# A change to a kernel

A Trainium2 kernel in Tile. Each change is traced through the code before it is run; then its result is given, and at the end why.

## The inputs

From the reference program:

~~~python
D_MODEL = 1024
BATCH = 1
SEQ = 256
DEPTH = 1
DEC_BATCH = 1
DEC_SEQ = 1024
PAST_LEN = 128
HEAD_DIM = 64
A_HEADS = 8
A_KV_HEADS = 2
A_WINDOW = 128
B_GROUPS = ((128, 1), (512, 4), (2048, 16))
B_HEADS_PER_GROUP = 4
B_HEADS = B_HEADS_PER_GROUP * len(B_GROUPS)
N_BIAS_HEADS = A_HEADS + B_HEADS
REL_BUCKETS = 32
REL_MAX_DISTANCE = 1024
D_FF = 4 * D_MODEL
A_Q = A_HEADS * HEAD_DIM
A_KV = A_KV_HEADS * HEAD_DIM
B_W = B_HEADS * HEAD_DIM
B_OUT = B_HEADS_PER_GROUP * HEAD_DIM
IN_COLS = A_Q + 2 * A_KV + 3 * B_W + 2 * D_MODEL
RMS_EPS = 1e-6
NEG_INF = -1e30
kernel_name = 'hybrid_gated_window_dilated_encoder'
_drawn_inputs = setup_inputs
def setup_inputs(seed: int = 0) -> dict:
    key = jax.random.key(seed)
    ks = jax.random.split(key, 14)
    def nrm(k, shape, scale):
        return scale * jax.random.normal(k, shape, jnp.float32)
    return {
        'x_prompt': nrm(ks[0], (BATCH, SEQ, D_MODEL), 1.0),
        'x_sample': nrm(ks[1], (DEC_BATCH, DEC_SEQ, D_MODEL), 1.0),
        'rel_bias': nrm(ks[2], (REL_BUCKETS, N_BIAS_HEADS), 0.5),
        'g_mix': 1.0 + nrm(ks[3], (DEPTH, D_MODEL), 0.05),
        'w_in': nrm(ks[4], (DEPTH, D_MODEL, IN_COLS), D_MODEL ** -0.5),
        'b_gate': nrm(ks[5], (DEPTH, 2 * D_MODEL), 0.1),
        'w_branch_a': nrm(ks[6], (DEPTH, A_Q, D_MODEL), A_Q ** -0.5),
        'w_branch_b': nrm(ks[7], (DEPTH, B_OUT, D_MODEL), B_OUT ** -0.5),
        'w_out': nrm(ks[8], (DEPTH, D_MODEL, D_MODEL), D_MODEL ** -0.5),
        'attn_sink': nrm(ks[9], (DEPTH, A_HEADS), 0.5),
        'g_mlp': 1.0 + nrm(ks[10], (DEPTH, D_MODEL), 0.05),
        'w_up': nrm(ks[11], (DEPTH, D_MODEL, D_FF), D_MODEL ** -0.5),
        'w_down': nrm(ks[12], (DEPTH, D_FF, D_MODEL), D_FF ** -0.5),
        'g_final': 1.0 + nrm(ks[13], (D_MODEL,), 0.05),
    }
def setup_inputs(seed=0):
    import zlib
    import numpy as np
    out = dict(_drawn_inputs(seed))
    spreads = {}
    factors = {'g_mix': 6.058, 'b_gate': 8.0, 'attn_sink': 8.0, 'g_mlp': 4.64}
    for name, (base, spread) in spreads.items():
        noise = np.random.default_rng([zlib.crc32(name.encode()), seed]).standard_normal(out[name].shape)
        drawn = base * np.exp(spread * noise) if base else spread * noise
        out[name] = __import__('jax').numpy.asarray(drawn.astype(out[name].dtype))
    for name, factor in factors.items():
        out[name] = (out[name] * factor).astype(out[name].dtype)
    return out
~~~

## The kernel

This version passes the check below. Parts that the changes do not touch are left out, as marked.

~~~python
from contextlib import ExitStack
import numpy as np
import concourse.bass as bass
import concourse.tile as tile
from concourse import mybir
from concourse._compat import with_exitstack
from concourse.masks import make_identity
F32 = mybir.dt.float32
F32R = mybir.dt.float32r
AF = mybir.ActivationFunctionType
ALU = mybir.AluOpType
P = 128
D = 1024
KC = D // P
# ... lines 15 to 18 left out
HD = 64
# ... lines 20 to 24 left out
BUCKETS, MAXD = 32, 1024
ROW = 2 * HD + 4
# ... lines 27 to 37 left out
HALVES = (slice(0, HD), slice(HD, P))
# ... lines 39 to 41 left out
def _constants():
    half = BUCKETS // 2
    exact = half // 2
    hots = []
    for step, window, same, _, _, length, zero in LINES:
# ... lines 47 to 49 left out
        large = exact + (np.log(np.maximum(n, 1) / exact) / np.log(MAXD / exact) * (half - exact)).astype(np.int32)
        b = np.where(r > 0, half, 0) + np.where(n < exact, n, np.minimum(large, half - 1))
# ... lines 52 to 77 left out
):
# ... lines 79 to 92 left out
    small = ctx.enter_context(tc.tile_pool(name="small", bufs=4))
# ... lines 94 to 96 left out
    def slot(name, shape=(P, D), dt=F32):
        return slots.tile(list(shape), dt, name=name, tag="m", bufs=N_M)
    def wslot(name, shape=(P, D), dt=F32):
        return slots.tile(list(shape), dt, name=name, tag="w", bufs=N_W)
    def qslot(name, shape, dt=F32):
        return narrows[0].tile(list(shape), dt, name=name, tag="q", bufs=N_Q)
    def bank(tag, name=None):
        return psum.tile([P, 512], F32, name=name or tag, tag=tag, bufs={"mm": 3, "sc": 2, "pt": 2, "pv": 1}[tag])
    class Chunk:
# ... lines 106 to 108 left out
        def __getitem__(self, i):
            rows, cols = i
            if cols.start >= NS:
                return self.p[rows, cols.start - NS : cols.stop - NS]
            return self.s[rows, cols]
# ... lines 114 to 116 left out
    class Wide:
# ... lines 118 to 129 left out
        def at(self, k, t0, n, nk=1):
            b = min(t0 // 512, 2)
            per = self.t[b, 0].shape[1]
# ... lines 133 to 135 left out
        def per(self, t0):
            return self.t[min(t0 // 512, 2), 0].shape[1]
    def split(hi, lo, src):
        nc.scalar.activation(hi, src, AF.Copy)
        nc.vector.tensor_tensor(lo, src, hi.bitcast(F32), op=ALU.subtract)
    def mm3(ps, pairs, few=4):
# ... lines 142 to 146 left out
    def run(gen):
        for _ in gen:
            pass
    specs, ready = [], []
    def spec_cols(src, c):
        specs.append((src[:, :, c : c + P], (P, KC, P), wslot))
    for c in PLAIN:
        spec_cols(w_in3, OFF_G + P * c)
    for c in range(0, KC, 4):
        specs.append((w_b3[:, :, P * c : P * c + 4 * P], (P, 2, 4 * P), wslot))
    for c in range(0, KC, 2):
# ... lines 158 to 164 left out
    def fetch():
        src, shape, _ = specs[len(raws)]
        raws.append(wslot("raw", shape))
        nc.sync.dma_start(raws[-1], src)
    def prepare_steps():
# ... lines 170 to 172 left out
        _, shape, make = specs[i]
        hi, lo = make("whi", shape, F32R), make("wlo", shape, F32R)
        ready.append((hi, lo))
        nc.scalar.activation(hi, raws[i], AF.Copy)
# ... lines 177 to 179 left out
        for _ in prepare_steps():
# ... lines 181 to 193 left out
    bg = const.tile([P, 2 * KC], F32, name="bg")
# ... lines 195 to 200 left out
    def copy(out, in_, scale=None):
        flip[0] ^= 1
        if flip[0]:
            nc.scalar.activation(out, in_, AF.Copy, scale=1.0 if scale is None else scale)
        elif scale is None:
# ... lines 206 to 210 left out
    scr_o = [dram.tile([P, AH * HD], F32, name=f"scr_o{t}") for t in range(NT)]
# ... lines 212 to 215 left out
    def toeplitz(i, cols, first, lo):
        a = lines[i][:, :, :]
        n, length, zero = LINES[i][4:]
        return bass.AP(a.tensor, a.offset + length * lo + zero + first, [[n * length - 1, P], [length, 2], [1, cols]])
    def line(which, make):
        h0, n, length, _ = LINES[which][3:]
# ... lines 222 to 227 left out
        ps = bank("pv", "line")
# ... lines 229 to 239 left out
    hp, xn = {}, {}
    def split_steps(hi, lo, src):
        nc.scalar.activation(hi, src, AF.Copy)
        yield
        nc.vector.tensor_tensor(lo, src, hi.bitcast(F32), op=ALU.subtract)
# ... lines 245 to 249 left out
    def steps_of(gen, n):
        for _ in range(n):
            next(gen, None)
# ... lines 253 to 255 left out
    def turn_halves(banks, srcs):
        for k, src in enumerate(srcs):
            for ps, r in zip(banks, HALVES):
                nc.tensor.transpose(ps[:, HD * k : HD * k + HD], src[r, :], ident[r, r])
    def turned(t, tags=("pt", "pt")):
        banks = []
        for h in range(2):
            ps = bank(tags[h], "tr")
            for i in range(4):
                k = 4 * h + i
                nc.tensor.transpose(ps[:, P * i : P * (i + 1)], xn[t][:, P * k : P * (k + 1)], ident)
            banks.append(ps.rearrange("p (i q) -> p i q", i=4))
        del xn[t]
        return banks
    def six(ps, lefts, rights, first, last, mid=None, late=False):
        seq = [x for (lh, ll), (rh, rl) in zip(lefts, rights) for x in ((rl, lh), (rh, ll), (rh, lh))]
# ... lines 272 to 278 left out
    def each(part, sub):
        hi, lo = part
        if sub is None:
            return [(hi[:, k, :], lo[:, k, :]) for k in range(KC)]
        if len(hi.shape) == 4:
            return [(hi[:, sub, k, :], lo[:, sub, k, :]) for k in range(4)]
        return [(hi[:, 4 * sub + k, :], lo[:, 4 * sub + k, :]) for k in range(4)]
    def seven(ps, which, right, sub, first=True, last=True, mid=None):
        six(ps, [left(which, k) for k in range(4)], each(right, sub), first, last, mid)
    def prompt(part, tag="pv", mid=None):
        ps = bank(tag)
        both = ps.rearrange("p (x t) -> p x t", x=2)
        for k, (rh, rl) in enumerate(each(part, None)):
            h = hp[k // 2][:, :, k % 2, :]
            nc.tensor.matmul(both, rh, h, start=k == 0, stop=k == KC - 1, skip_group_check=True)
            nc.tensor.matmul(ps[:, :NP], rl, h[:, 0, :], start=False, stop=k == KC - 1, skip_group_check=True)
            if mid and k == KC // 2 - 1:
                mid()
        return ps
    def right_pair(cols, out, make=wslot, halt=False):
        eng = nc.vector if halt else nc.gpsimd
        raw = [make("raw", (P, KC, P)) for _ in range(2)]
        for i in range(2):
            nc.sync.dma_start(raw[i], cols[i])
# ... lines 303 to 312 left out
        for src, shape in ((raw[0], (P, KC, P)), (ta, (P, 2, 4, P)), (tb, (P, 2, 4, P)), (raw[1], (P, KC, P))):
            out.append((wslot("whi", shape, F32R), wslot("wlo", shape, F32R)))
# ... lines 315 to 319 left out
    scr_qa = [dram.tile([2, 2, HD, T], F32, name=f"scr_qa{c}") for c in range(4)]
    scr_ka = dram.tile([2, 2, HD, T], F32, name="scr_ka")
    scr_qb = [[dram.tile([P, T], F32, name=f"scr_qb{g}{i}") for i in range(2)] for g in range(3)]
    scr_kb = [[dram.tile([P, T], F32, name=f"scr_kb{g}{i}") for i in range(2)] for g in range(3)]
    scr_g = [dram.tile([P, T], F32, name=f"scr_g{c}") for c in range(2 * KC)]
    scr_h = [dram.tile([P, 2, 2, 512], F32, name=f"scr_h{i}") for i in range(2)]
    shared = {}
    def load_unit(u):
# ... lines 328 to 331 left out
        if u % 2 == 0:
            kk = [slot("kk", (P, NS), F32R) for _ in range(2)]
            for i in range(2):
                for r in HALVES:
# ... lines 336 to 339 left out
        for h in range(2):
            for a in range(2):
                nc.sync.dma_start(st["q"][h].s[HALVES[a], :].bitcast(F32), scr_qa[u][a, h, :, :NS])
# ... lines 343 to 350 left out
    def load_prompt(u, st):
        for h in range(2):
            st["q"][h].p = qslot("qp", (P, NP), F32R)
            for a in range(2):
                nc.sync.dma_start(st["q"][h].p[HALVES[a], :].bitcast(F32), scr_qa[u][a, h, :, NS:])
# ... lines 356 to 394 left out
    def attention_b(make):
# ... lines 396 to 423 left out
        def scores(j):
# ... lines 425 to 428 left out
            banks = [bank("sc") for _ in range(2)]
            for b, (g, i, tiles) in enumerate(steps[j]):
                whole, *flat = bias[max(x for x in bias if x <= (j, b))]
                for x, (t, (pieces, W, c0)) in enumerate(tiles):
# ... lines 433 to 435 left out
                    for h in range(2):
                        ps, d = banks[h], HALVES[h]
# ... lines 438 to 454 left out
        def transposes(j):
# ... lines 456 to 460 left out
            banks = [bank("pt") for _ in HALVES]
            turn_halves(banks, srcs)
            return [(ps, len(srcs)) for ps in banks]
        def turned_rows(j, banks):
            pt = make("pt", (P, 8, P))
            live[j] = pt, live[j][1]
            for r, (ps, a) in zip(HALVES, banks):
                copy(pt[:, :a, r], ps[:, : HD * a].rearrange("p (i q) -> p i q", q=HD))
                yield
        def values_of(j):
            (pt, st), v = live.pop(j), rows.pop(j)
            pv = bank("pv")
            first = 0
            for b, (g, i, tiles) in enumerate(steps[j]):
                for x, (t, (pieces, W, _)) in enumerate(tiles):
                    for h in range(2):
                        c = P * (2 * b + x) + HD * h
                        for k in range(W // P):
                            for a, r in enumerate(HALVES):
                                nc.tensor.matmul(pv[r, c : c + HD], pt[:, first + 2 * k + h, r],
                                                 v[:, b, x + a * (len(pieces) - 1) + k, HALVES[h]],
# ... lines 482 to 484 left out
        def leave(j, pv, st):
            o = make("o", (P, 4, ROW), n=2)
            for b, (g, i, tiles) in enumerate(steps[j]):
                c, nt = 2 * b, len(tiles)
                if b == 0 or nt != len(steps[j][0][2]) or nt == 1:
                    m = 4 if b == 0 and nt == len(steps[j][1][2]) == 2 else nt
                    nc.scalar.activation(o[:, c : c + m, : 2 * HD],
                                         pv[:, P * c : P * (c + m)].rearrange("p (x c) -> p x c", c=P), AF.Copy)
                    nc.gpsimd.tensor_copy(o[:, c : c + m, 2 * HD :], st[:, c : c + m, :])
# ... lines 494 to 503 left out
        for j in range(n + 2):
            out = values_of(j - 2) if 0 <= j - 2 < n else None
            banks = transposes(j - 1) if 0 <= j - 1 < n else None
            posts = scores(j) if j < n else []
            side = turned_rows(j - 1, banks) if banks else iter(())
# ... lines 509 to 538 left out
    def h_at(k, t0, n):
        if t0 >= NS:
            q = slice(t0 - NS, t0 - NS + n)
            return tuple(hp[k // 2][:, x, k % 2, q] for x in range(2))
        (hi, lo), c, q = home(t0 // P, k), k % 2, slice(t0 % 512, t0 % 512 + n)
        return hi[:, c, q], lo[:, c, q]
    with ExitStack() as pre:
        late = pre.enter_context(tc.tile_pool(name="values", bufs=1))
        def own(name, shape, dt=F32, n=1):
            return late.tile(list(shape), dt, name=name, tag=name, bufs=n)
# ... lines 549 to 552 left out
        nc.vector.memset(gm_row[:HD, :], 0.0)
        nc.vector.memset(gm_row[HD : P - 1, :], 0.0)
# ... lines 555 to 560 left out
        def load_v(v, i):
            raw = v_raw[v, i] = slot("vraw", (P, 2, NV[v]))
            ks = slice(2 * i, 2 * i + 2)
# ... lines 564 to 575 left out
        def square(t):
            xn[t] = slot("xn")
            ss = small.tile([P, 1], F32, name="ss")
            nc.scalar.activation(xn[t], xs[t], AF.Square, accum_out=ss)
            sds[t] = small.tile([P, 1], F32, name="sd")
            nc.scalar.activation(sds[t], ss, AF.Sqrt, bias=eps, scale=1.0 / D)
        def scale(t):
            rs = small.tile([P, 1], F32, name="rs")
            nc.vector.reciprocal(rs, sds.pop(t))
            nc.vector.scalar_tensor_tensor(xn[t], xs.pop(t), rs, gm, op0=ALU.mult, op1=ALU.mult)
        def two(name):
            return [slot(name, (P, 2, 512)) for _ in range(2)]
        def turn(t):
# ... lines 589 to 595 left out
            banks = turned(t, ("pt", "sc"))
            yield
            jobs = []
            for h in range(2):
                cols = slice(P * (t % 4), P * (t % 4) + P)
                for i in range(2):
                    to = home(t, 4 * h + 2 * i) if t < 8 else tuple(hp[2 * h + i][:, x] for x in range(2))
                    jobs.append((to, cols, banks[h][:, 2 * i : 2 * i + 2, :]))
            for (hi, _), cols, src in jobs:
                nc.scalar.activation(hi[:, :, cols], src, AF.Copy)
            for i, ((hi, lo), cols, src) in enumerate(jobs):
                if (t, i) == (0, 2):
                    yield
                nc.vector.tensor_tensor(lo[:, :, cols], src, hi[:, :, cols].bitcast(F32), op=ALU.subtract)
# ... lines 610 to 616 left out
            for i in range(2):
                p0, p1 = (banks[h][:, 2 * i : 2 * i + 2, :] for h in range(2))
                if t < 4:
                    nc.scalar.activation(raw[A11][i][:, :, cols], p0, AF.Copy)
                    nc.scalar.activation(raw[A12][i][:, :, cols], p1, AF.Copy)
                else:
                    nc.vector.tensor_tensor(raw[S3][i][:, :, cols], raw[A11][i][:, :, cols], p0, op=ALU.subtract)
                    nc.vector.tensor_tensor(raw[S1][i][:, :, cols], raw[A11][i][:, :, cols],
                                            raw[S3][i][:, :, cols], op=ALU.subtract)
                    nc.vector.tensor_tensor(raw[S1][i][:, :, cols], raw[S1][i][:, :, cols], p1, op=ALU.add)
        raw = {}
        def values(t, v, ps, ks=range(KC), terms=range(3)):
            n = NV[v]
            for k in ks:
                lh, ll = h_at(k, P * t, P)
                rh, rl = (x[:, k % 2, :] for x in v_parts[v, k // 2])
                for j in terms:
                    a, b = ((lh, rh), (lh, rl), (ll, rh))[j]
                    nc.tensor.matmul(ps[:, :n], a, b, start=k == 0 and j == 0, stop=k == KC - 1 and j == 2)
        def evac(t, v, ps):
            rows = slice(P * t, P * t + P)
# ... lines 638 to 640 left out
            else:
                nc.scalar.activation(vo, ps[:, : NV[v]], AF.Copy)
# ... lines 643 to 666 left out
        idle = bank("sc", "idle")
        spread_gm = []
        for h in range(3):
            for _ in range((3, 0, 2)[h]):
                nc.tensor.matmul(idle[:, :P], ident, ident, start=True, stop=True)
            if h < 2:
                ps = bank(("mm", "pv")[h], "g")
                nc.tensor.matmul(ps, last_one, gm_row[:, 512 * h : 512 * h + 512], start=True, stop=True)
                spread_gm.append(ps)
        def scale_first(t):
# ... lines 677 to 679 left out
            for h in range(2):
                c = slice(512 * h, 512 * h + 512)
                nc.vector.scalar_tensor_tensor(xn[t][:, c], x[:, c], rs, spread_gm[h], op0=ALU.mult, op1=ALU.mult)
# ... lines 683 to 690 left out
        run(first_v)
# ... lines 692 to 694 left out
        run(split_v(0, 1))
        square(2)
        run(split_v(0, 2))
# ... lines 698 to 701 left out
        run(split_v(0, 3))
        square(3)
        scale(3)
        pss = [bank("mm", "v") for _ in range(2)]
# ... lines 706 to 721 left out
        for t in range(2, NT):
# ... lines 723 to 731 left out
            if t < 6:
                run(split_v(1, t - 2))
            if t > 7:
                next(b0)
            ps = bank("mm", "v")
# ... lines 737 to 740 left out
        def more():
# ... lines 742 to 749 left out
        side = more()
# ... lines 751 to 753 left out
        for t in (4, 5, 6, 7, 8, 9, 0, 1, 2, 3):
            ps = bank("mm", "v")
            values(t, 1, ps)
            steps_of(side, 3)
            evac(t, 1, ps)
        run(side)
    if True:
        both = first_part.enter_context(tc.tile_pool(name="both", bufs=1))
        ticks, stores = [0], []
        def stage(name, shape=(P, 512), dt=F32, n=1):
            n = {"c": 2, "z": N_Z}.get(name, n)
            return both.tile(list(shape), dt, name=name, tag=name, bufs=n)
# ... lines 766 to 770 left out
        class Rows:
# ... lines 772 to 783 left out
            def direct(self, t0, n, ps):
                out, a = self.views(t0, n, ps)
                nc.scalar.activation(out, a, AF.Copy, scale=self.scale)
        class Parts:
# ... lines 788 to 797 left out
            def direct(self, t0, n, ps):
                hi, lo = self.pieces(t0, n)
                nc.scalar.activation(hi, ps[:, :n], AF.Copy, scale=self.scale)
                nc.vector.scalar_tensor_tensor(
                    lo, ps[:, :n], self.scale, hi.bitcast(F32), op0=ALU.mult, op1=ALU.subtract)
        class Gate:
# ... lines 804 to 810 left out
            def direct(self, t0, n, ps):
                z = stage("z")[:, :n]
                nc.scalar.activation(z, ps[:, :n], AF.Copy)
# ... lines 814 to 824 left out
        def prompt_sum(to, ps):
            c = stage("c")
            nc.scalar.activation(c[:, :NP], ps[:, NP:], AF.Copy, scale=to.scale)
            to.sum(NS, NP, ps[:, :NP], c[:, :NP])
        def pair(b, parts, cols, nxt, hooks, beside):
            one, two = (out_of(c) for c in cols)
            x, y = bank("mm", "x"), bank("mm", "y")
            np_ = []
            nb = right_pair([w_in3[:, :, c : c + P] for c in nxt], np_, halt=True) if nxt else iter(())
            seven(x, A11, parts[0], 0, last=False, mid=beside)
            c1 = stage("c")
            nc.scalar.activation(c1, x, AF.Copy, scale=one.scale)
            beside()
            steps_of(b, 2)
# ... lines 839 to 841 left out
            steps_of(b, 2)
            pa = prompt(parts[0], "mm", beside)
# ... lines 844 to 849 left out
            nc.scalar.activation(c2, x, AF.Copy, scale=one.scale)
            beside()
            steps_of(b, 2)
            z = bank("mm", "z")
            seven(z, S3, parts[1], 1, last=False, mid=beside)
            c7 = stage("c")
            nc.scalar.activation(c7, z, AF.Copy, scale=two.scale)
            beside()
            next(hooks, None)
            def halfway():
                beside()
                steps_of(nb, 1)
            seven(x, S1, parts[2], 0, False, False, halfway)
            two.sum(512, 512, x, c7)
            steps_of(nb, 1)
# ... lines 865 to 868 left out
            steps_of(nb, 2)
# ... lines 870 to 874 left out
            prompt_sum(two, prompt(parts[3], "mm", beside))
# ... lines 876 to 882 left out
        b, p = iter(()), parts0
        att_b = attention_b(stage)
        for j in range(len(PAIRS)):
            if j == len(PAIRS) - 1:
                hooks = entering()
            else:
                hooks = line((4, 5, 2, 3, 1, 0)[j], stage) if j < len(LINES) else iter(())
            b, p = pair(b, p, PAIRS[j], PAIRS[j + 1] if j + 1 < len(PAIRS) else None, hooks, tick)
        run(att_b)
# ... lines 892 to 900 left out
    if True:
        att_pool = ExitStack()
        att = att_pool.enter_context(tc.tile_pool(name="att", bufs=3))
        def a3(name, shape=(P, 2, 3 * P), n=3, dt=F32):
            return att.tile(list(shape), dt, name=name, tag=name, bufs=n)
# ... lines 906 to 911 left out
        def scores(u, t):
# ... lines 913 to 917 left out
            for h in range(2):
                ps = bank("sc")
# ... lines 920 to 935 left out
        def transposes(u, t, tag):
            W = tiles[t][1]
            s = live[u, t]
            live[u, t] = a3("pt", (P, 6, P), 2)
            srcs = [s[:, h, P * b : P * b + P] for b in range(W // P) for h in range(2)]
            banks = [bank(tag) for _ in HALVES]
            turn_halves(banks, srcs)
            return live[u, t], banks, len(srcs)
        def turned_rows(pt, banks, n):
            for ps, r in zip(banks, HALVES):
                nc.scalar.activation(pt[:, :n, r], ps[:, : HD * n].rearrange("p (i q) -> p i q", q=HD), AF.Copy)
        def values_of(*steps):
            pv = bank("pv")
            for x, (u, t) in enumerate(steps):
                lo, W, _ = tiles[t]
                pt = live.pop((u, t))
                v, rest = units[u][0]["v"]
                for h in range(2):
                    c = P * x + HD * h
                    for b in range(W // P):
                        k = lo + b
                        src = v[:, k, HALVES[u // 2]] if k < 8 else rest[:, k - 8, HALVES[u // 2]]
                        for r in HALVES:
                            nc.tensor.matmul(pv[r, c : c + HD], pt[:, 2 * b + h, r], src,
                                             start=b == 0, stop=b == W // P - 1)
            o = qslot("o", (P, 2, P))
            nc.scalar.activation(o, pv[:, : 2 * P].rearrange("p (x c) -> p x c", c=P), AF.Copy)
# ... lines 963 to 970 left out
        def logits():
# ... lines 972 to 974 left out
            ws, coming = {}, iter(())
            for c, b in seq:
# ... lines 977 to 981 left out
                ps = bank("mm")
                yield from mm3(ps[:, :n], [((hi[:, k, :], lo[:, k, :]), h_at(k, t0, n)) for k in range(KC)],
# ... lines 984 to 994 left out
        def alpha_steps(i, t):
            r = rows_b[i, t]
            nm, ls = r[:, :, :, 2 * HD : 2 * HD + 2], r[:, :, :, 2 * HD + 2 :]
            mm = small.tile([P, 2, 2], F32, name="mm_", tag="m")
            nc.vector.tensor_tensor(mm, nm[:, :, 0], nm[:, :, 1], op=ALU.min)
            nc.vector.tensor_tensor(mm, mm, nm[:, :, 2], op=ALU.min)
            e = alphas[i, t] = small.tile([P, 2, 3, 2], F32, name="e", tag="e", bufs=2)
            nc.vector.tensor_tensor(e, mm.unsqueeze(2).to_broadcast([P, 2, 3, 2]), nm, op=ALU.subtract)
# ... lines 1003 to 1011 left out
        def merge(i, t):
            r, e = rows_b.pop((i, t)), alphas.pop((i, t))
            for j in range(2):
                o = r[:, j, :, : 2 * HD].rearrange("p g (h d) -> p g h d", h=2)
                nc.vector.tensor_tensor(o, o, e[:, j].unsqueeze(3).to_broadcast([P, 3, 2, HD]), op=ALU.mult)
# ... lines 1017 to 1020 left out
            nc.vector.tensor_tensor(m, r[:, :, 0, : 2 * HD], r[:, :, 1, : 2 * HD], op=ALU.add)
            nc.vector.tensor_tensor(m, m, r[:, :, 2, : 2 * HD], op=ALU.add)
            yield
        def merges_of(seq):
# ... lines 1025 to 1035 left out
            for n, x in enumerate(seq):
                now = merge(*x)
                next(now)
                coming = alpha_steps(*seq[n + 1]) if n + 1 < len(seq) else iter(())
# ... lines 1040 to 1050 left out
    mT = Wide("mT", KC, F32, ())
    if True:
# ... lines 1053 to 1055 left out
        def turn_merged(t, tag="sc"):
# ... lines 1057 to 1059 left out
            ps = bank(tag)
# ... lines 1061 to 1064 left out
            for hi, _, src in parts:
                nc.scalar.activation(hi, src, AF.Copy)
# ... lines 1067 to 1070 left out
        def load_o(t):
            rows_o[t] = slot("o", (P, AH, HD))
            nc.sync.dma_start(rows_o[t], scr_o[t].rearrange("p (h d) -> p h d", h=AH))
        def divide(t):
            o = rows_o[t]
            nc.vector.tensor_tensor(o, o, l_a[:, :, t].unsqueeze(2).to_broadcast([P, AH, HD]), op=ALU.mult)
        def turn_a(t):
# ... lines 1078 to 1081 left out
            ps = bank("pt")
# ... lines 1083 to 1090 left out
            for hi, _, src in parts:
                nc.scalar.activation(hi, src, AF.Copy)
# ... lines 1093 to 1109 left out
        for name, shape, n in (("bias", (P, 2, 3 * P), 2), ("pt", (P, 6, P), 2), ("s", (P, 2, 3 * P), 4)):
            a3(name, shape, n)
        steps_of(fill, 16)
        for i in range(0, len(order) + 4, 2):
            for j in range(2):
                pieces = []
                if i < len(order):
                    u, t = order[i + j]
                    if t == 4 and u < 3:
                        units[u + 1] = load_unit(u + 1), load_bias(u + 1, lambda name, shape: a3(name, shape, 2))
                    if i >= 36:
                        turn_merged(i + j - 36, "mm")
# ... lines 1122 to 1128 left out
                if (i, j) == (2, 1):
                    steps_of(fill, 1)
                if j and 0 < i < len(order) + 2:
                    pieces = [transposes(*order[i - 2], "pt"), transposes(*order[i - 1], "sc")][::-1]
# ... lines 1133 to 1140 left out
                steps_of(fill, 2 if i > len(order) - 2 or j and i > 30 else 1)
# ... lines 1142 to 1144 left out
        run(merges)
# ... lines 1146 to 1148 left out
        jobs = [(x, b, c) for b in range(3) for x in "ba" for c in range(KC if x == "b" else 4)]
        jobs += [("a", b, c) for b in range(3) for c in range(4, KC)]
        sgs = {}
        def load_gate(i):
            if i < len(jobs):
                x, b, c = jobs[i]
                t0, n = BLOCKS[b]
                if c % 2 == 0:
                    z = slot("sg", (P, 2, 512))
                sgs[i] = z[:, c % 2, :n] if c % 2 == 0 else sgs[i - 1, 0][:, 1, :n]
                sgs[i, 0] = z if c % 2 == 0 else None
                nc.sync.dma_start(sgs[i], scr_g[c + KC * (x == "b")][:, t0 : t0 + n])
        def open_gate(i):
            if i < len(jobs):
                c = jobs[i][2] + KC * (jobs[i][0] == "b")
                nc.scalar.activation(sgs[i], sgs[i], AF.Sigmoid, bias=bg[:, c : c + 1])
        m_parts = {}
        def part(t, hh):
            if t >= NT:
                return
            n = 2 if hh else KC
            mhi = [qslot("mhi", (P, n, P), F32R) if hh else slot("mhi", (P, n, P), F32R) for _ in range(KC // n)]
            mlo = slot("mlo", (P, KC, P), F32R)
            for c in range(0, KC, 2):
                split(mhi[c // n][:, c % n : c % n + 2, :], mlo[:, c : c + 2, :], mT.at(c, P * t, P, 2))
            m_parts[t] = [(mhi[k // n][:, k % n, :], mlo[:, k, :]) for k in range(KC)]
        load_gate(0)
        load_gate(1)
        load_o(2)
        load_gate(2)
        load_gate(3)
        load_o(3)
        for i in range(4):
            divide(i)
            if i < 3:
                open_gate(i)
            steps_of(fill, 2)
        run(fill)
        load_gate(4)
        load_gate(5)
        side = {0: [(turn_a, 0)], 1: [(low_a, 0), (turn_a, 1)], 2: [(low_a, 1), (turn_merged, 4)],
                3: [(low_b, 4), (turn_a, 2)], 4: [(turn_merged, 5), (low_a, 2), (turn_a, 3)],
                5: [(low_b, 5), (turn_merged, 6), (low_a, 3)], 6: [(divide, 4), (low_b, 6), (turn_merged, 7)],
                7: [(divide, 5), (low_b, 7)], 9: [(turn_a, 4), (divide, 6)], 10: [(low_a, 4), (turn_a, 5)],
                11: [(low_a, 5), (divide, 7)], 13: [(turn_a, 6)], 14: [(low_a, 6)], 15: [(turn_a, 7)],
                16: [(low_a, 7), (divide, 8)], 17: [(turn_merged, 8), (divide, 9)],
                18: [(low_b, 8), (turn_merged, 9)], 19: [(low_b, 9)],
                20: [(turn_a, 8)], 21: [(low_a, 8)], 22: [(turn_a, 9)], 23: [(low_a, 9)]}
        for i, (x, b, c) in enumerate(jobs):
            t0, n = BLOCKS[b]
            load_gate(i + 6)
            if i in (41, 43):
                part(i // 43, 0)
            if i in (0, 1, 2, 3, 8, 9):
                load_o(i + 4 if i < 4 else i)
            for f, t in side.get(i, ()):
                f(t)
            open_gate(i + 3)
            if i in (1, 4, 22, 31):
                fetch()
            elif i in (5, 8, 33, 35):
                w_as[(5, 8, 33, 35).index(i)] = weight(0)
            elif i in (38, 40, 42, 44):
                prepare()
            hi, lo = w_bs[c // 4] if x == "b" else w_as[c // 2]
            per, src = (4, (ob_hi, ob_lo)) if x == "b" else (2, (o_hi, o_lo))
            cols = slice(P * (c % per), P * (c % per) + P)
            ps = bank("mm")
            run(mm3(ps[:, :n], [((hi[:, k, cols], lo[:, k, cols]), tuple(y.at(k, t0, n) for y in src))
                                for k in range(2 if x == "b" else 4)]))
            if (b, 0) not in mT.t:
                mT.block(b)
            m, sg = mT.at(c, t0, n), sgs.pop(i)
            if x == "b":
                nc.vector.tensor_tensor(m, ps[:, :n], sg, op=ALU.mult)
            else:
                nc.vector.tensor_tensor(sg, ps[:, :n], sg, op=ALU.mult)
                nc.vector.tensor_tensor(m, m, sg, op=ALU.add)
    att_pool.close()
    x2 = [slot(f"x2_{t}") for t in range(NT)]
    for t in range(NT):
# ... lines 1230 to 1265 stand in the diff
                nc.vector.tensor_tensor(s2[i][:, :, q], s1[i][:, :, q], a11[i][:, :, q], op=ALU.subtract)
                yield
            for i in range(2):
                nc.vector.tensor_tensor(a21[i][:, :, q], a11[i][:, :, q], a21[i][:, :, q], op=ALU.subtract)
                yield
    combined = {}
    def combine_last(i):
        s2, a12 = combined[S2], combined[S4]
        nc.vector.tensor_tensor(a12[i], a12[i], s2[i], op=ALU.subtract)
    def second_pair(out):
        raw = [wslot("raw", (P, KC, P)) for _ in range(2)]
        for i in range(2):
            nc.sync.dma_start(raw[i], w_up3[:, :, P * (2 + i) : P * (3 + i)])
        yield
        def parts(src):
            out.append((wslot("whi", src.shape, F32R), wslot("wlo", src.shape, F32R)))
            return split_steps(*out[-1], src)
        yield from parts(raw[0])
        b11, b21, b12, b22 = raw[0][:, :4], raw[0][:, 4:], raw[1][:, :4], raw[1][:, 4:]
        ta, tb = wslot("ta", (P, 2, 4, P)), wslot("tb", (P, 2, 4, P))
        nc.vector.tensor_tensor(tb[:, 0], b12, b11, op=ALU.subtract)
        nc.vector.tensor_tensor(ta[:, 1], b22, b12, op=ALU.subtract)
        nc.vector.tensor_tensor(ta[:, 0], b22, tb[:, 0], op=ALU.subtract)
        yield
        yield from parts(ta)
        nc.vector.tensor_tensor(tb[:, 1], b21, ta[:, 0], op=ALU.subtract)
        yield from parts(tb)
        yield from parts(raw[1])
    def right_up(j, out, make=wslot):
        return right_pair([w_up3[:, :, c : c + P] for c in (2 * P * j, 2 * P * j + P)], out, make)
    with ExitStack() as pre:
        late = pre.enter_context(tc.tile_pool(name="late", bufs=4))
        def lslot(name, shape=(P, D), dt=F32):
            return late.tile(list(shape), dt, name=name, tag="l4", bufs=6)
        for i in (4, 5, 6):
            specs[n_out + i] = specs[n_out + i][:2] + (lslot,)
        gm = slot("gm2")
        nc.sync.dma_start(gm, g_mlp[0].partition_broadcast(P))
        xn = {}
        p0 = []
        b0 = right_up(0, p0, slot)
        def ahead():
            yield from b0
            yield from halves(A11, raws_h[0, 0])
            yield from halves(A12, raws_h[0, 1])
        more, sums = ahead(), combine()
        for hh in range(2):
            sl = slice(512 * hh, 512 * hh + 512)
            ws = [weight(0) for _ in range(4)]
            for t in range(NT):
                m = m_parts.pop(t)
                ps = bank("mm")
                run(mm3(ps, [(m[k], (ws[k // 2][0][:, k % 2, :], ws[k // 2][1][:, k % 2, :]))
                             for k in range(KC)]))
                if hh == 0:
                    nc.vector.tensor_tensor(x2[t][:, sl], x2[t][:, sl], ps, op=ALU.add)
                    part(t + 2, hh)
                    if 2 <= t < 6:
                        prepare()
                    if 0 < t < 5:
                        fetch()
                    if t > 7:
                        part(t - 8, 1)
# ... lines 1329 to 1335 stand in the diff
                ss = small.tile([P, 1], F32, name="ss")
                nc.scalar.activation(xn[t], x2[t], AF.Square, accum_out=ss)
                sd = small.tile([P, 1], F32, name="sd")
                nc.scalar.activation(sd, ss, AF.Sqrt, bias=eps, scale=1.0 / D)
                if 0 < t < 7:
                    next(more)
                steps_of(sums, (0, 1, 4)[max(t - 7, 0)])
                rs = small.tile([P, 1], F32, name="rs")
                nc.vector.reciprocal(rs, sd)
                nc.vector.scalar_tensor_tensor(xn[t], x2[t], rs, gm, op0=ALU.mult, op1=ALU.mult)
                nc.sync.dma_start(scr_x[t], x2[t])
                next(turning, None)
                part(t + 2, hh)
                steps_of(more, (1, 1, 1, 1, 1, 3, 2, 0, 0, 0)[t])
                steps_of(sums, (2, 3)[t - 7] if 6 < t < 9 else 0)
        run(sums)
        run(halves(S2, combined[S2]))
    narrow.close()
    NG = FF // P // 8
    ORDER = (S1, A11, S2, S3, S4, A22, A12)
    C11, C12, C21, C22 = range(4)
    TO = ((C22, C12), (C11,), (C12,), (C21, C22), (C12,), (C21,), (C11,))
    JOBS = [(n, 2 * p + i) for p in range(NG // 2) for n in range(7) for i in range(2)]
    class Down:
        def __init__(self):
            self.blocks, self.sums, self.raw, self.rights, self.lefts = {}, {}, {}, {}, {}
            self.t, self.tags, self.late, self.banks, self.rs = {}, 0, None, {}, {}
        def make(self, name, shape=(P, 2, 512), dt=F32):
            return self.late.tile(list(shape), dt, name=name, tag="l4", bufs=8)
        def block(self, g, k, h, make=wslot, queue=None):
            b = self.blocks[g, k, h] = [make("raw", (P, 2, 512)) for _ in range(2)]
            for i in range(2):
                j = 4 * g + 2 * i
                (queue or nc.sync).dma_start(b[i], w_down4[:, j : j + 2, k, 512 * h : 512 * h + 512])
        def loads(self, n, g):
            if n == 1:
                self.block(g, 1, 1, slot)
            elif n == 4:
                self.block(g, 1, 0, slot)
            elif n == 5 and g < NG - 2:
                self.block(g + 2, 0, 0)
                self.block(g + 2, 0, 1)
        def combine(self, n, g, eng=None):
            at = lambda k, h: self.blocks[g, k, h]
            if n == 0:
                self.t[g] = [slot("t1", (P, 2, 512)) for _ in range(2)]
                jobs = self.t[g], at(0, 1), at(0, 0)
            elif n == 2:
                jobs = self.t[g], at(1, 1), self.t[g]
            elif n == 3:
                jobs = at(0, 1), at(1, 1), at(0, 1)
            elif n == 5:
                jobs = self.t[g], at(1, 0), self.t[g]
            else:
                return
            for o, a, b in zip(*jobs):
                (eng or nc.gpsimd).tensor_tensor(o, a, b, op=ALU.subtract)
        def source(self, n, g):
            if n in (0, 2, 5):
                return self.t[g]
            return self.blocks[(g,) + {1: (0, 0), 3: (0, 1), 4: (1, 1), 6: (1, 0)}[n]]
        def right(self, n, g, make):
            out = []
            for src in self.source(n, g):
                hi, lo = make("dhi", (P, 2, 512), F32R), make("dlo", (P, 2, 512), F32R)
                split(hi, lo, src)
                out += [(hi[:, k, :], lo[:, k, :]) for k in range(2)]
            self.rights[n, g] = out
        def fetch(self, n, g):
            i = ORDER[n]
            raw = self.raw[n, g] = [slot("uraw", (P, 2, 512)) for _ in range(2)]
            for k in range(2):
                nc.sync.dma_start(raw[k], scr_u[g][:, i, 2 * k : 2 * k + 2, :512])
            raw.append(slot("uraw", (P, 4, P)))
            nc.sync.dma_start(raw[2], scr_u[g][:, i, :, 512:])
        def left(self, n, g, k):
            raw = self.raw[n, g][k]
            if k < 2:
                hi, lo = slot("uhi", (P, 2, 512), F32R), slot("ulo", (P, 2, 512), F32R)
            else:
                last = slot("up", (P, 2, 4, P), F32R)
                hi, lo = last[:, 0], last[:, 1]
            split(hi, lo, raw)
            self.lefts.setdefault((n, g), []).append((hi, lo))
        def at(self, n, g, t, k):
            if t == 4:
                return tuple(x[:, k, :] for x in self.lefts[n, g][2])
            return tuple(x[:, k % 2, P * t : P * t + P] for x in self.lefts[n, g][k // 2])
        def row(self, c, t):
            return (8 if t == 4 else t) if c < 2 else (9 if t == 4 else t + 4)
        def total(self, c, t):
            key, sub = ((c, t // 2), t % 2) if t < 4 else ((None, c // 2), c % 2)
            if key not in self.sums:
                self.sums[key] = slot("v", (P, 2, 512))
            return self.sums[key][:, sub, :]
        def residual(self, c):
            h = c % 2
# ... lines 1433 to 1473 left out
        def bank(self, n, t, first):
            if first and n not in (2, 3):
                tag = ("mm", "pt", "sc", "mm", "pt", "sc", "mm", "pv")[self.tags % 8]
                self.tags += 1
                self.banks[t] = bank(tag, "dn")
            return self.banks[t]
# ... lines 1480 to 1491 left out
        def scale_steps(self, c, t):
# ... lines 1493 to 1496 left out
            nc.scalar.activation(b, b, AF.Copy, scale=rs)
# ... lines 1498 to 1502 left out
        def go(self):
            with tc.tile_pool(name="down", bufs=1) as self.late:
                for s, (n, g) in enumerate(JOBS):
# ... lines 1506 to 1511 left out
                    for t in range(5):
                        ps = self.bank(n, t, g % 2 == 0)
# ... lines 1514 to 1518 left out
                        scaling = iter(())
                        if final is not None and t:
                            self.spread(final, t - 1)
                            scaling = self.scale_steps(final, t - 1)
                            steps_of(scaling, 1 if t < 4 else 2)
# ... lines 1524 to 1528 left out
                        elif final is not None:
                            self.square(final, t)
                        steps_of(scaling, 1)
                    if final is not None:
                        self.spread(final, 4)
                        run(self.scale_steps(final, 4))
    with ExitStack() as pre:
# ... lines 1536 to 1545 left out
        def first_two(j, parts):
            x, y = bank("mm", "x"), bank("pt", "y")
            seven(x, A11, parts[0], 0, last=False)
            c1 = stage("c7", 512)
            nc.scalar.activation(c1, x, AF.Copy)
            seven(y, A12, parts[0], 1)
            opened[j] = x, y, c1
        def up(j, b, parts, hooks):
            def prompt_out(ps, dst):
                c = stage("cp", NP, 2)
                nc.scalar.activation(c, ps[:, NP:], AF.Copy)
                nc.vector.tensor_tensor(c, ps[:, :NP], c, op=ALU.add)
                for i, d in enumerate(dst):
                    relu2(d[:, 512:], c[:, P * i : P * i + P])
            u = [stage(f"u{i}", TH) for i in range(7)]
            u11, u12, u22, u21 = u[A11], u[A12], u[A22], u[S3]
            nb = np_ = None
            if j == 1:
                x, y, c1 = opened.pop(j)
                z = bank("sc", "z")
            else:
                x, y, z = bank("mm", "x"), bank("pt" if j else "sc", "y"), bank("sc", "z")
                seven(x, A11, parts[0], 0, last=False)
                c1 = stage("c1", 512)
                nc.scalar.activation(c1, x, AF.Copy)
                steps_of(b, 2)
                next(hooks, None)
                seven(y, A12, parts[0], 1)
            if j > 1:
                relu2_sum(u11[:, :512], y, c1)
            steps_of(b, 2)
            if j:
                pa = prompt(parts[0])
            if j + 1 < FF // P // 2:
                np_ = []
                nb = right_up(j + 1, np_) if j else second_pair(np_)
                next(nb)
            next(hooks, None)
            seven(x, S2, parts[1], 0, False, False)
            c2 = stage("c2", 512)
            nc.scalar.activation(c2, x, AF.Copy)
            if j == 1:
                relu2_sum(u11[:, :512], y, c1)
            if j:
                prompt_out(pa, (u11, u21))
            steps_of(b, 2)
            next(hooks, None)
            seven(z, S3, parts[1], 1, last=False)
            c7 = stage("c7", 512)
            nc.scalar.activation(c7, z, AF.Copy)
            next(hooks, None)
            seven(x, S1, parts[2], 0, False, False)
            if not j:
                steps_of(nb, 2)
            relu2_sum(u22[:, :512], x, c7)
            next(hooks, None)
            if j and nb:
                steps_of(nb, 3)
            seven(z, A22, parts[2], 1, False)
            if j:
                relu2_sum(u21[:, :512], z, c2)
            next(hooks, None)
            if not j:
                first_two(1, np_)
                next(hooks, None)
                relu2_sum(u11[:, :512], y, c1)
                relu2_sum(u21[:, :512], z, c2)
            seven(x, S4, parts[3], 1, False)
            relu2(u12[:, :512], x)
            next(hooks, None)
            if not j:
                steps_of(nb, 1)
                prompt_out(prompt(parts[0]), (u11, u21))
                steps_of(nb, 2)
            prompt_out(prompt(parts[3], "pv" if j else "mm"), (u12, u22))
            if not j:
                steps_of(nb, 1)
            join = nc.gpsimd if j else nc.vector
            join.tensor_tensor(u[S1], u21, u22, op=ALU.add)
            join.tensor_tensor(u[S2], u[S1], u11, op=ALU.subtract)
            join.tensor_tensor(u[S3], u11, u21, op=ALU.subtract)
            join.tensor_tensor(u[S4], u12, u[S2], op=ALU.subtract)
            for i in (A11, S1, A22, S2, S3, A12, S4):
                nc.sync.dma_start(scr_u[j // 4][:, i, j % 4, :], u[i])
            next(hooks, None)
            return nb, np_
# ... lines 1632 to 1638 stand in the diff
            yield
            run(halves(A22, combined[A22]))
            yield
            yield
            combine_last(1)
            run(halves(S4, combined[S4]))
            yield
            split_prompt()
            yield
        b = b0, p0
        down = Down()
        last = FF // P // 2 - 1
        for j in range(last + 1):
            b = up(j, *b, entering() if not j else down.begin() if j == last else iter(()))
    down.go()
_INS = ["x_prompt", "x_sample", "rel_bias", "g_mix", "w_in", "b_gate", "w_branch_a", "w_branch_b", "w_out",
        "attn_sink", "g_mlp", "w_up", "w_down", "g_final"]
_OUTS = [((1, NP, D), "float32"), ((1, NS, D), "float32")]
def kernel(**inputs):
    import concourse.bacc as bacc
    from concourse.bass_utils import run_bass_kernel_spmd
    nc = bacc.Bacc("TRN2", target_bir_lowering=False, num_devices=1)
    arrays, args = {}, []
    for name, a in [(n, inputs[n]) for n in _INS] + [("hot", _constants())]:
        a = np.ascontiguousarray(a)
        arrays[f"in_{name}_dram"] = a
        args.append(nc.dram_tensor(f"in_{name}_dram", a.shape, mybir.dt.from_np(a.dtype), kind="ExternalInput").ap())
    for i, (shape, dtype) in enumerate(_OUTS):
        dt = mybir.dt.from_np(np.dtype(dtype))
        args.append(nc.dram_tensor(f"out_{i}_dram", shape, dt, kind="ExternalOutput").ap())
    with tile.TileContext(nc) as tc:
        encoder_kernel(tc, *args)
    r = run_bass_kernel_spmd(nc, [arrays], core_ids=[0])
    return tuple(r.results[0][f"out_{i}_dram"] for i in range(len(_OUTS)))
~~~

## The check

Each version is built for the chip and then run in the instruction-level simulator with its race detector on. The run must end, and the outputs must be finite and agree with the reference within bounds. A version can fail by a data race, a semaphore race, a deadlock, NaN or inf, wrong values, a read of memory that it has not written, or a refusal by the build. The simulator fills memory that was never written with NaN and refuses most reads of bytes that still belong to an earlier tile. Tile gives a tile its slot at its first write; tiles of one tag take their slots in the order in which the code first writes them, while other ready work may be reordered; a deadlock over slots is found when the kernel is built.

## Change 1, to the kernel above

~~~diff
--- before.py
+++ after.py
@@ -1230,36 +1230,40 @@
         nc.sync.dma_start(x2[t], x_rows(t))
     hp_raw = {}
     raws_h = {}
-    def turn_prompt(t, tags=("pt", "pt")):
-        if not hp_raw:
+    def turn_two(t):
+        if t == 8:
             for i in range(2):
                 hp_raw[i] = slot("praw", (P, 4, NP))
-        cols = slice(P * (t - 8), P * (t - 7))
-        banks = turned(t, tags)
+        elif t % 4 == 0:
+            for k in range(2):
+                raws_h[t // 4, k] = [slot("hraw", (P, 2, 512)) for _ in range(2)]
+        banks = [[bank(tag, "tr") for _ in HALVES] for tag in ("pt", "mm" if t == 8 else "sc")]
+        for x in range(2):
+            turn_halves(banks[x], [xn[t + x][:, P * k : P * k + P] for k in range(KC)])
+            del xn[t + x]
         yield
-        for h in range(2):
-            nc.scalar.activation(hp_raw[h][:, :, cols], banks[h], AF.Copy)
+        for x in range(2):
+            for ps, r in zip(banks[x], HALVES):
+                src = ps.rearrange("p (k q) -> p k q", k=KC)
+                c = P * ((t + x) % 4) + r.start
+                for k in range(0, KC, 4 if t == 8 else 2):
+                    if t == 8:
+                        out = hp_raw[k // 4][:, :, c : c + HD]
+                    else:
+                        out = raws_h[t // 4, k // 4][k % 4 // 2][:, :, c : c + HD]
+                    nc.scalar.activation(out, src[:, k : k + out.shape[1], :], AF.Copy)
+            yield
     def split_prompt():
         for i in range(4):
             hp[i] = slot("ph", (P, 2, 2, NP), F32R)
             split(hp[i][:, 0], hp[i][:, 1], hp_raw[i // 2][:, i % 2 * 2 : i % 2 * 2 + 2, :])
         hp_raw.clear()
-    def turn_sample(t):
-        half, cols = t // 4, slice(P * (t % 4), P * (t % 4) + P)
-        if t % 4 == 0:
-            for k in range(2):
-                raws_h[half, k] = [slot("hraw", (P, 2, 512)) for _ in range(2)]
-        banks = turned(t)
-        yield
-        for h in range(2):
-            for i in range(2):
-                nc.scalar.activation(raws_h[half, h][i][:, :, cols], banks[h][:, 2 * i : 2 * i + 2, :], AF.Copy)
     def combine():
         a11, a12, a21, a22 = raws_h[0, 0], raws_h[0, 1], raws_h[1, 0], raws_h[1, 1]
         s1 = [slot("s1", (P, 2, 512)) for _ in range(2)]
         s2 = [slot("s2", (P, 2, 512)) for _ in range(2)]
         combined.update({S1: s1, S2: s2, S3: a21, A22: a22, S4: a12})
-        for q in (slice(0, 3 * P), slice(3 * P, 4 * P)):
+        for q in (slice(0, 2 * P), slice(2 * P, 4 * P)):
             for i in range(2):
                 nc.vector.tensor_tensor(s1[i][:, :, q], a21[i][:, :, q], a22[i][:, :, q], op=ALU.add)
                 yield
@@ -1329,7 +1333,7 @@
                     elif t in (6, 7):
                         next(more)
                     continue
-                turning = (turn_sample if t < 9 else turn_prompt)(t - 1) if t else iter(())
+                turning = turn_two(t - 2) if t in (2, 4, 6, 8) else turning if t else iter(())
                 next(turning, None)
                 nc.vector.tensor_tensor(x2[t][:, sl], x2[t][:, sl], ps, op=ALU.add)
                 xn[t] = slot("xn", (P, D))
@@ -1632,7 +1636,7 @@
         def entering():
             run(halves(S3, combined[S3]))
             yield
-            run(turn_prompt(9))
+            run(turn_two(8))
             combine_last(0)
             yield
             run(halves(S1, combined[S1]))
~~~

### Trace

1. The hunks in order.
 - `turn_prompt` and `turn_sample` become the generator `turn_two(t)`. It turns token tiles t and t+1 through four banks ("pt" twice, then "sc" twice, or "mm" twice at t == 8) with `turn_halves`, and copies into `hraw` or `praw` tiles of tag "m".
 - `combine` now splits its columns 0:256 and 256:512, where it had 0:384 and 384:512.
 - The loop starts `turn_two(t - 2)` at t = 2, 4, 6, 8 and otherwise keeps the running generator.
 - `entering` runs `turn_two(8)` in place of `turn_prompt(9)`.

2. Shapes. Eight sources of 64 columns fill one bank: `ps[:, HD * k : HD * k + HD]` reaches 512 at k = 7. The first bank holds tokens 0-63 and the second 64-127. The view `"p (k q) -> p k q"` is [128, 8, 64]. For samples, `raws_h[t // 4, k // 4][k % 4 // 2][:, :, c : c + HD]` is [128, 2, 64]; k = 0, 2, 4, 6 select [0][0], [0][1], [1][0], [1][1], the same features as the old code. For t = 8 the output is [128, 4, 64], with c = 0, 64, 128, 192 across the 256 prompt columns. Shapes and indices match.

3. PSUM. Could two row tiles write one bank? The sources `src[r, :]` at partitions 0 and 64 go to different `ps`, so the row-tile collision described in the Trainium skill's "PSUM — Partial Sum Buffer" does not arise. In `entering`, x holds one "mm" bank, y and the later z use "sc", and `turn_two(8)` takes two "mm" out of 3 and two "pt" out of 2. That fits.

4. Loop schedule. `turn_two` yields after the transposes, then after the copies of each of the two tiles. Each pass of hh = 1 calls `next(turning, None)` twice, once at the top and once after `scr_x`.
 - t = 2: transposes of 0 and 1; late, copies of 0.
 - t = 3: top, copies of 1; late, end.
 - t = 4: transposes of 2 and 3; late, copies of 2.
 - t = 5: top, copies of 3.
 - t = 6: transposes of 4 and 5; late, copies of 4. t = 7: top, copies of 5.
 - t = 8: transposes of 6 and 7; late, copies of 6. t = 9: top, copies of 7.

5. `combine`. Each column range has six steps: s1 and s2 for i = 0, the same for i = 1, then two a21 writes. Calls are two at t = 7, one and three at t = 8, four at t = 9, then `run(sums)`. Columns 0:256 therefore use tiles 4 and 5, copied by the top of t = 7. Columns 256:512 start at t = 9, after tile 7's copy. The new split matches the new schedule.

6. `more` is the other reader of the `hraw` tiles in this loop: `yield from b0`, then `halves(A11, raws_h[0, 0])`. Its schedule is unchanged. Does it start only after tile 3 is copied? The calls are:
 - hh = 0: `elif t in (6, 7): next(more)` gives 2.
 - hh = 1, t = 0: 1, total 3.
 - t = 1, 2, 3: one `next(more)` and one from `steps_of` each, totals 5, 7, 9.
 - t = 4: `next(more)` is number 10; late, after the second `next(turning)`, `steps_of(more, 1)` is number 11.
 - t = 5: number 12, then 13 to 15. t = 6: 16 to 18. Nothing after that.

7. How long is `b0`? It is `right_up`, hence `right_pair`, whose middle is left out. `up` bounds it. For j >= 2 the generator gets `next(nb)` and `steps_of(nb, 3)` in the previous call, then `steps_of(b, 2)` three times before `parts[2]` and `parts[3]` are read: 1 + 3 + 6 = 10. No later call finishes it, so its writes are complete within 10 advances. The remaining 8 of the 18 calls fit two `halves` of two tiles each, with an activation step and a subtract step per tile. So call 11 is the first step of `halves(A11, ...)`.

8. The old code at call 11: `turn_sample(3)` was made at t = 4, and its copies came at the late `next(turning)` of that pass, just ahead of `steps_of(more, ...)`. All 512 columns of `raws_h[0, 0]` were written.

9. The new code at call 11: the late `next(turning, None)` of t = 4 copies only tile 2, columns 256:384. Columns 384:512 of `raws_h[0, 0][0]` are written by the top call of t = 5, later in the code. Call 11 issues `nc.scalar.activation(hi, src, AF.Copy)`, with src the `hraw` tile; the body of `halves` is left out, but `split_steps` takes a whole source. It reads 128 columns of each of two features that this tile has not written. Tile takes dependencies from code order, so the later copy becomes a write after the read and cannot fill the bytes in time. The finding stands.

10. Could the step count shift by one and close it? A start at call 10 is earlier still. A start at call 12 would follow the top call of t = 5 and be safe, but would need an advance of `b0` that the `up` bound leaves no work for.

11. The rest. In "m", the new order holds one extra `xn` at t = 3 and t = 7. At t = 9 it holds `xn[8]` and `xn[9]` where the old code held `xn[9]` and two `praw`. The count N_M is left out, so no total is formed. In `entering`, both `praw` tiles are fully written by `run(turn_two(8))` ahead of `split_prompt`.

12. Weighing. Banks, shapes and `combine` fit the paired turns, but the unchanged `more` schedule reads the first A11 tile one pass too early. The missing bytes are certain on every schedule, because the copy comes after the read in code. The simulator is expected to meet them as unwritten bytes, or bytes still owned by the slot's earlier tile, before any NaN spreads to an output. The forecast is a read of unwritten memory.

Verdict before the run: it reads memory that it has not written, or goes out of bounds (chance of passing: 8 in 100).

### Result

The version read memory that it had not written, or went out of bounds.

~~~text
RuntimeError: Attempt to read data for sbuf tensor hraw_9575 (id: 1130) accessed memory that's potentially conflicting with
  - mhi_9353 (line 98, id: 1094)
~~~

## Trying a fix

Step 9 found it: the read of `hraw_9575` meets bytes still owned by the earlier tile `mhi_9353`, at call 11 of `more`. The repair must put that call after tile 3's copy; moving one advance from t = 4 to t = 5 keeps the paired turns and all 18 calls.

~~~diff
--- before.py
+++ after.py
@@ -1351,5 +1351,5 @@
                 next(turning, None)
                 part(t + 2, hh)
-                steps_of(more, (1, 1, 1, 1, 1, 3, 2, 0, 0, 0)[t])
+                steps_of(more, (1, 1, 1, 1, 0, 4, 2, 0, 0, 0)[t])
                 steps_of(sums, (2, 3)[t - 7] if 6 < t < 9 else 0)
         run(sums)
~~~

Call 11 becomes the `next(more)` of t = 5, behind that pass's top `next(turning, None)`, so tile 3 is copied first. Calls 12 to 15 follow late in t = 5, and later counts agree with before. `xn[5]` is now first written ahead of the first split tile, with the same tiles held afterwards. The main remaining risk is the paired turn's extra `xn` in tag "m", whose count N_M is left out; a pass is likely. Chance of passing: 84 in 100.

The patched version passed the check.

The run confirms that the order is mended and that tag "m" still fits with `xn[5]` written ahead of the first split tile; the patched version was not run on a chip. That call 11 starts `halves` rests, in trace and try, on left-out bodies. The patch cures the fault. It gives up the first split's place in pass t = 4. Copying both tiles late in that pass would be another place to mend.

## Why change 1 failed

A read must stand in the code after every write whose bytes it needs, since dependencies are taken from code order, as step 9 applies it. In the passing kernel `turn_sample(3)` supplied that order: its copies came at the late `next(turning, None)`, just ahead of the read. On a chip the stale bytes would enter the hi part of the A11 operand (not run).

The trace in hindsight. The forecast was right and reached the real cause. Step 9 decided it, on the count of step 6 and the bound of step 7. Step 7 rested on left-out lines: the bodies of `right_pair` and `halves` are not printed. The failure and the pass of the patched version support its eleventh-call start. The result also settles which of step 12's two forms the error takes: bytes still owned by an earlier tile. The total of "m" that step 11 left unformed did not stop the build of the patched version.

To carry over. When a change pairs or delays the steps of one generator, recount by pass every other hand-paced generator that reads its tiles, and check that each whole-tile read follows the copy of the last columns.
